# A change to a kernel

A Trainium2 kernel in Tile. Each change is traced through the code before it is run; then its result is given, and at the end why.

## The inputs

From the reference program:

~~~python
D_MODEL = 1024
BATCH = 1
SEQ = 512
DEPTH = 4
N_MIXERS = 3
GRID_W = 64
D_FF = -(-8 * D_MODEL // (3 * 256)) * 256
NORM_EPS = 1e-6
NEG_INF = -1e30
QBLK = 128
A_GROUPS = ((128, 1), (512, 4), (2048, 16))
A_NG = len(A_GROUPS)
A_HEAD_DIM = 64
A_HEADS = D_MODEL // A_HEAD_DIM
A_QKV = 3 * A_NG * A_HEADS * A_HEAD_DIM
B_HEAD_DIM = 128
B_HEADS = D_MODEL // B_HEAD_DIM
B_KV_HEADS = 2
B_ROPE_THETA = 10000.0
B_QKV = (B_HEADS + 2 * B_KV_HEADS) * B_HEAD_DIM
C_HEADS = 16
C_Q_LORA = 384
C_KV_LORA = 256
C_NOPE = 64
C_ROPE = 32
C_V = 64
C_ROPE_THETA = 10000.0
C_IN = C_Q_LORA + C_KV_LORA + C_ROPE
N_A = (DEPTH + 2) // 3
N_B = (DEPTH + 1) // 3
N_C = DEPTH // 3
kernel_name = 'hybrid_dilated_axial_mla_encoder'
_drawn_inputs = setup_inputs
def setup_inputs(seed: int = 0) -> dict:
    key = jax.random.key(seed)
    ks = jax.random.split(key, 20)
    f32 = jnp.float32
    def w(k, shape, fan_in):
        return jax.random.normal(k, shape, f32) * (fan_in ** -0.5)
    def g(k, shape):
        return 1.0 + 0.05 * jax.random.normal(k, shape, f32)
    return {
        'x': jax.random.normal(ks[0], (BATCH, SEQ, D_MODEL), f32),
        'norm_mix_pre': g(ks[1], (DEPTH, D_MODEL)),
        'norm_mix_post': g(ks[2], (DEPTH, D_MODEL)),
        'norm_ffn_pre': g(ks[3], (DEPTH, D_MODEL)),
        'norm_ffn_post': g(ks[4], (DEPTH, D_MODEL)),
        'ffn_wg': w(ks[5], (DEPTH, D_MODEL, D_FF), D_MODEL),
        'ffn_wu': w(ks[6], (DEPTH, D_MODEL, D_FF), D_MODEL),
        'ffn_wd': w(ks[7], (DEPTH, D_FF, D_MODEL), D_FF),
        'a_wqkv': w(ks[8], (N_A, D_MODEL, A_QKV), D_MODEL),
        'a_wo': w(ks[9], (N_A, A_HEADS * A_HEAD_DIM, D_MODEL), A_HEADS * A_HEAD_DIM),
        'b_wqkv': w(ks[10], (N_B, D_MODEL, B_QKV), D_MODEL),
        'b_qnorm': g(ks[11], (N_B, B_HEAD_DIM)),
        'b_knorm': g(ks[12], (N_B, B_HEAD_DIM)),
        'b_wo': w(ks[13], (N_B, B_HEADS * B_HEAD_DIM, D_MODEL), B_HEADS * B_HEAD_DIM),
        'c_win': w(ks[14], (N_C, D_MODEL, C_IN), D_MODEL),
        'c_qnorm': g(ks[15], (N_C, C_Q_LORA)),
        'c_kvnorm': g(ks[16], (N_C, C_KV_LORA)),
        'c_wuq': w(ks[17], (N_C, C_Q_LORA, C_HEADS * (C_NOPE + C_ROPE)), C_Q_LORA),
        'c_wukv': w(ks[18], (N_C, C_KV_LORA, C_HEADS * (C_NOPE + C_V)), C_KV_LORA),
        'c_wo': w(ks[19], (N_C, C_HEADS * C_V, D_MODEL), C_HEADS * C_V),
    }
def setup_inputs(seed=0):
    import zlib
    import numpy as np
    out = dict(_drawn_inputs(seed))
    spreads = {}
    factors = {'b_knorm': 2.848, 'c_qnorm': 8.0}
    for name, (base, spread) in spreads.items():
        noise = np.random.default_rng([zlib.crc32(name.encode()), seed]).standard_normal(out[name].shape)
        drawn = base * np.exp(spread * noise) if base else spread * noise
        out[name] = __import__('jax').numpy.asarray(drawn.astype(out[name].dtype))
    for name, factor in factors.items():
        out[name] = (out[name] * factor).astype(out[name].dtype)
    return out
~~~

## The kernel

This version passes the check below. Parts that the changes do not touch are left out, as marked.

~~~python
import math
from contextlib import ExitStack
import numpy as np
import concourse.bass as bass
import concourse.tile as tile
from concourse import mybir
from concourse.masks import make_identity
F32 = mybir.dt.float32
F32R = mybir.dt.float32r
AF = mybir.ActivationFunctionType
ALU = mybir.AluOpType
AX = mybir.AxisListType
P = 128
S = 512
D = 1024
NB = S // P
KD = D // P
# ... lines 18 to 25 left out
def _slope(g, h):
    n = A_NG * A_HEADS
    return float(np.float32(2.0 ** (-8.0 * (g * A_HEADS + h + 1) / n)))
def const_tables():
# ... lines 30 to 38 left out
    dist = np.concatenate([t0, t1, t2], axis=1)
# ... lines 40 to 43 left out
    t = np.arange(S)
    cs, sn = [], []
    for pos in (t // 64, t % 64):
        a = angles(pos, 64)
        c, s = np.cos(a), np.sin(a)
        cs += [c, c]
        sn += [-s, s]
    bcos = np.concatenate(cs, axis=1).astype(f)
# ... lines 52 to 56 left out
    sc = f(96.0 ** -0.5)
    cq = np.empty((P, S), f)
    cq[:64] = -sc
    cq[64:96] = -(ccos.T * sc)
    cq[96:] = -(csin.T * sc)
    return {
        "t_dist": dist,
# ... lines 64 to 68 left out
class Filler:
    def __init__(self, gen, done):
        self.gen, self.done, self.credit = gen, done, 0.0
    def step(self):
        c = next(self.gen, None)
        if c is None or c == "wait":
            self.credit = 0.0
            return False
        self.credit -= c
        return True
    def run(self, us):
        self.credit += us
        while self.credit > 0 and self.step():
            pass
    def until(self, key):
        while key not in self.done and self.step():
            pass
class Net:
    def __init__(self, ctx, tc, a):
        self.tc, self.nc, self.a = tc, tc.nc, a
# ... lines 89 to 95 stand in the diff
        self.ident = self.base.tile([P, P], F32, name="ident")
        make_identity(nc, self.ident)
        self.mhalf = self.base.tile([P, 8], F32, name="mhalf")
        nc.vector.memset(self.mhalf, -0.5)
        self.h = [self.base.tile([P, D], F32, name=f"h{t}") for t in range(NB)]
        self.yh = self.base.tile([P, KD, S + 64], F32R, name="yh")
        self.yl = self.base.tile([P, KD, S + 64], F32R, name="yl")
        self.n = 0
    def uid(self, s):
        self.n += 1
        return f"{s}_{self.n}"
    def bank(self, tag):
        return self.ps.tile([P, 512], F32, tag=tag, name=self.uid("ps" + tag))
    def split(self, hi, lo, src, eng=None):
        nc = self.nc
        nc.scalar.activation(hi, src, AF.Copy)
        (eng or nc.vector).tensor_tensor(lo, src, hi.bitcast(F32), op=ALU.subtract)
    def wtiles(self):
        raw = self.wp.tile([P, 1024], F32, tag="raw", name=self.uid("raw"), bufs=3)
        hi = self.wp.tile([P, 1024], F32R, tag="whi", name=self.uid("whi"))
        lo = self.wp.tile([P, 1024], F32R, tag="wlo", name=self.uid("wlo"))
        return raw, hi, lo
    def wload(self, src, shape):
        n = int(np.prod(shape))
        raw, hi, lo = self.wtiles()
        names = "abc"[: len(shape)]
        view = lambda x: x[:, :n].rearrange(
            f"p ({' '.join(names)}) -> p {' '.join(names)}", **dict(zip(names, shape)))
        self.nc.sync.dma_start(out=view(raw), in_=src)
        for c in (slice(0, n // 2), slice(n // 2, n)):
            self.split(hi[:, c], lo[:, c], raw[:, c])
        return view(hi), view(lo)
    def mm3(self, out, sh, sl, mh, ml, start, stop):
        nc = self.nc
        nc.tensor.matmul(out, sh, mh, start=start, stop=False)
        nc.tensor.matmul(out, sh, ml, start=False, stop=False)
        nc.tensor.matmul(out, sl, mh, start=False, stop=stop)
    def gain(self, row, pool, tag):
        g = pool.tile([P, D], F32, tag=tag, name=self.uid("gain"), bufs=1)
        self.nc.gpsimd.dma_start(out=g, in_=row.partition_broadcast(P))
        return g
    def rstd(self, ss, n, count):
        nc = self.nc
        v = self.small.tile([P, 8], F32, tag="var", name=self.uid("var"))
        nc.vector.tensor_scalar(v[:, :n], ss, 1.0 / count, EPS, op0=ALU.mult, op1=ALU.add)
        r = self.small.tile([P, 8], F32, tag="rstd", name=self.uid("rstd"))
        nc.gpsimd.tensor_tensor(r[:, :n], v[:, :n], self.mhalf[:, :n], op=ALU.pow)
        return r
    def pre_norm(self, t, gain):
# ... lines 145 to 148 left out
        for c in hv:
            ss.append(self.small.tile([P, 1], F32, tag="ss", name=self.uid("ss")))
# ... lines 151 to 153 left out
        v = self.small.tile([P, 1], F32, tag="v0", name=self.uid("v0"))
# ... lines 155 to 166 left out
    def norm_t(self, t, yn, wrap):
        for i, tag in enumerate(("p", "o")):
# ... lines 169 to 172 left out
            src = pt.rearrange("p (k t) -> p k t", k=4)
            ks = slice(4 * i, 4 * i + 4)
# ... lines 175 to 180 left out
        for _ in range(min(n, len(self.pending))):
            self.pending.pop(0)()
    def rows_out(self, yp, stat, nf, w, acc_in, final, late=None, R=3):
        nc = self.nc
        npair = nf // 2
        v0 = {}
# ... lines 187 to 194 left out
        def evac(t, half, bank):
# ... lines 196 to 205 left out
            src = bank
            if acc_in:
                nc.vector.tensor_tensor(y, bank, y, op=ALU.add)
                src = y
# ... lines 210 to 222 left out
        def one(bank, f, t, wt):
            sh, sl = stat(f)
            tb = slice(t * P, (t + 1) * P)
# ... lines 226 to 229 left out
        ws, banks = {}, {}
        if late is None:
            banks = {t: self.bank("aass"[t]) for t in range(NB)}
            for pr in range(npair):
                wt = load(0, pr)
# ... lines 235 to 255 left out
        banks = {t: self.bank("popo"[t]) for t in range(NB)}
        cut = npair - R if final is not None else npair
        for pr in range(cut):
            wt = load(1, pr)
# ... lines 260 to 281 left out
    def ffn(self, i, final):
        nc, tc = self.nc, self.tc
        wg, wu, wd = self.a["ffn_wg"][i], self.a["ffn_wu"][i], self.a["ffn_wd"][i]
        with ExitStack() as es:
            hp = es.enter_context(tc.tile_pool(name=self.uid("hp"), bufs=13, reuse_waits="tile"))
            yp = es.enter_context(tc.tile_pool(name=self.uid("yp"), bufs=1, reuse_waits="tile"))
            hT = {}
            def gate_up(fp):
                wt = {}
                def load(m):
                    w = (wg, wu)[m]
                    wt[m] = [self.wload(w[kk * 512:(kk + 1) * 512, fp * 256:(fp + 1) * 256]
                                        .rearrange("(k p) f -> p k f", p=P), (4, 256)) for kk in range(2)]
                def mm(m, j, ms):
                    for k in range(KD):
                        wh, wl = wt[m][k // 4]
                        self.mm3(bk[m][j][:, ms], wh[:, k % 4, j * P:(j + 1) * P], wl[:, k % 4, j * P:(j + 1) * P],
                                 self.yh[:, k, ms], self.yl[:, k, ms], k == 0, k == KD - 1)
                bk = [[self.bank(t) for t in ("a", "s")], [self.bank(t) for t in ("p", "o")]]
                if fp == 0:
                    self.flush(len(self.pending) - 2)
                    load(0)
                    mm(0, 0, slice(0, 256))
                    mm(0, 1, slice(0, 256))
                    self.flush(1)
                    load(1)
                    mm(1, 0, slice(0, 256))
                    self.flush(1)
                    mm(1, 1, slice(0, 256))
                    for m in range(2):
                        for j in range(2):
                            mm(m, j, slice(256, 512))
                else:
                    for m in range(2):
                        load(m)
                        for j in range(2):
                            mm(m, j, slice(0, 512))
                for j in range(2):
                    f = 2 * fp + j
                    sg = yp.tile([P, 512], F32, tag="sg", name=self.uid("sg"), bufs=2)
                    nc.scalar.activation(sg, bk[0][j], AF.Silu)
                    nc.vector.tensor_tensor(sg, sg, bk[1][j], op=ALU.mult)
                    ht = hp.tile([P, 2, 512], F32R, tag="hT", name=self.uid("hT"))
                    self.split(ht[:, 0, :], ht[:, 1, :], sg)
                    hT[f] = ht
            c1 = 12
            stat = lambda c: lambda f: (hT[c + f][:, 0, :], hT[c + f][:, 1, :])
            for fp in range(c1 // 2):
                gate_up(fp)
            acc = [yp.tile([P, D], F32, tag=f"y{t}", name=self.uid("y")) for t in range(NB)]
            for _ in self.rows_out(yp, stat(0), c1, wd[:c1 * P, :], acc, None):
                pass
            for fp in range(c1 // 2, NF // 2):
                gate_up(fp)
            for _ in self.rows_out(yp, stat(c1), NF - c1, wd[c1 * P:, :], acc, final):
                pass
    def mixer_a(self, j, final):
# ... lines 339 to 465 stand in the diff
            for i in range(2):
# ... lines 467 to 544 stand in the diff
            banks[g, s] = self.bank("aass"[n])
            for k in range(KD):
                qk_mm(banks[g, s], wts[g, s], slice(0, 256), k)
            self.flush(1)
# ... lines 549 to 604 stand in the diff
        nc = self.nc
        units = [(h, b) for h in heads for b in range(NB)]
        pr, ob, pt = {}, {}, {}
        def scores(h, b):
            q, k, v, vc, dst = get(h)
            qs = slice(b * P, (b + 1) * P)
            sp = self.bank("s")
            self.mm3(sp, q[0][:, qs], q[1][:, qs], k[0], k[1], True, True)
            m = self.small.tile([P, 1], F32, tag="m", name=self.uid("m"))
            nc.vector.tensor_reduce(m, sp, axis=AX.X, op=ALU.min)
            x = ap.tile([P, S], F32, tag="pr", name=self.uid("pr"), bufs=4 if G == 1 else 3)
            l = self.small.tile([P, 1], F32, tag="l", name=self.uid("l"))
            nc.scalar.activation(x, sp, AF.Exp, bias=m, scale=-1.0, accum_out=l)
            r = self.small.tile([P, 1], F32, tag="r", name=self.uid("r"))
            nc.vector.reciprocal(r, l)
            nc.gpsimd.tensor_scalar(x, x, r, 1.0, op0=ALU.mult, op1=ALU.mult)
            pr[h, b] = x
        def transposes(h, b):
            x = pr.pop((h, b))
            tp = self.bank("p")
            for c in range(NB):
                nc.tensor.transpose(tp[:, c * P:(c + 1) * P], x[:, c * P:(c + 1) * P], self.ident)
            i = b % G
            if i == 0:
                pt[h, b // G] = [ap.tile([P, NB, G * P], F32R, tag=f"pt{n}", name=self.uid("pt"), bufs=4 if G == 1 else 3)
                                 for n in range(2)]
            t = pt[h, b // G]
            qs = slice(i * P, (i + 1) * P)
            self.split(t[0][:, :, qs], t[1][:, :, qs], tp.rearrange("p (c q) -> p c q", c=NB))
        def values(h, b):
            if b % G != G - 1:
                return
            q, k, v, vc, dst = get(h)
            t = pt.pop((h, b // G))
            if b == G - 1:
                ob[h] = self.bank("o")
            qs = slice((b // G) * G * P, (b + 1) * P)
            for c in range(NB):
                self.mm3(ob[h][:M, qs], v[0][:, c, vc], v[1][:, c, vc], t[0][:, c, :], t[1][:, c, :],
                         c == 0, c == NB - 1)
            if b == NB - 1:
                self.split(dst[0], dst[1], ob.pop(h)[:M, :])
                self.odone.add(h)
        for n in range(len(units) + lv):
            if n < len(units):
                before(*units[n])
# ... lines 651 to 657 left out
    def mixer_tail(self, eo, es, w, final, ready, before_last=None, src=None):
        holder = {}
        def late():
            if before_last:
                before_last()
            es.close()
            holder["yp"] = eo.enter_context(self.tc.tile_pool(name=self.uid("yp"), bufs=1, reuse_waits="tile"))
        class YP:
            def tile(self, *a, **k):
                return holder["yp"].tile(*a, **k)
        def stat(f):
            assert ready(f), f
            return src(f) if src else (self.yh[:, f, :S], self.yl[:, f, :S])
        return Filler(self.rows_out(YP(), stat, KD, w, None, final, late), set())
    def mixer_b(self, j, final):
        nc, tc = self.nc, self.tc
        w = self.a["b_wqkv"][j]
        yh, yl = self.yh, self.yl
        eo = ExitStack()
        qo = eo.enter_context(tc.tile_pool(name=self.uid("bqo"), bufs=1, reuse_waits="tile"))
        qT = [qo.tile([P, 8, S], F32R, name=self.uid("qT")) for _ in range(2)]
        es = eo.enter_context(ExitStack())
        qp = es.enter_context(tc.tile_pool(name=self.uid("bqk"), bufs=1, reuse_waits="tile"))
        ap = es.enter_context(tc.tile_pool(name=self.uid("bpr"), bufs=2, reuse_waits="tile"))
# ... lines 682 to 685 left out
        for nm, src in (("c", "t_bcos"), ("s", "t_bsin")):
# ... lines 687 to 690 left out
        kpool = kp.enter_context(tc.tile_pool(name=self.uid("bk"), bufs=1, reuse_waits="tile"))
        for who, src, sc in (("k", "b_knorm", 1.0), ("q", "b_qnorm", -(P ** -0.5))):
# ... lines 693 to 704 left out
        def rope(bk, n, t, who, dst, d0):
# ... lines 706 to 711 left out
            xn = ap.tile([P, 4, P], F32, tag="xn", name=self.uid("xn"))[:, :n, :]
            nc.vector.tensor_tensor(xn, x, r[:, :n].unsqueeze(2).to_broadcast([P, n, P]), op=ALU.mult)
            xs = ap.tile([P, 4, P], F32, tag="xs", name=self.uid("xs"), bufs=1)[:, :n, :]
            x5 = xn.rearrange("p h (a s f) -> p h a s f", a=2, s=2)
            o5 = xs.rearrange("p h (a s f) -> p h a s f", a=2, s=2)
            st = tabs[who, "s"][:, t, :].rearrange("p (a s f) -> p a s f", a=2, s=2)
# ... lines 718 to 724 left out
            def tr():
                tp = self.bank("p")
# ... lines 727 to 732 left out
        done = set()
        def chunk(ci):
            c0 = (1024, 0, 512)[ci]
            wt = [self.wload(w[kk * 256:(kk + 1) * 256, c0:c0 + 512].rearrange("(k p) f -> p k f", p=P),
                             (2, 512)) for kk in range(4)]
            trs = []
            for t in range(NB):
                bk = self.bank("a")
                tb = slice(t * P, (t + 1) * P)
                for k in range(KD):
                    wh, wl = wt[k // 2]
# ... lines 744 to 765 left out
        ap2 = es.enter_context(tc.tile_pool(name=self.uid("bat"), bufs=2, reuse_waits="tile"))
        q0 = Filler(chunk(1), done)
# ... lines 768 to 770 left out
        self.odone = set()
# ... lines 772 to 775 left out
        wo = self.mixer_tail(eo, es, self.a["b_wo"][j], final, lambda f: f in self.odone,
                             src=lambda f: (qT[0][:, f, :], qT[1][:, f, :]))
# ... lines 778 to 788 left out
    def mixer_c(self, j, final):
# ... lines 790 to 792 left out
        yh, yl = self.yh, self.yl
        eo = ExitStack()
        es = eo.enter_context(ExitStack())
        cp = es.enter_context(tc.tile_pool(name=self.uid("cc"), bufs=1, reuse_waits="tile"))
        ap = es.enter_context(tc.tile_pool(name=self.uid("ca"), bufs=2, reuse_waits="tile"))
# ... lines 798 to 804 left out
        for k0, nm, n in ((0, "c_qnorm", 384), (3, "c_kvnorm", 256)):
# ... lines 806 to 818 left out
                xs = ap.tile([P, 32], F32, tag="xs", name=self.uid("xs"))
# ... lines 820 to 836 left out
        def chunk(ci):
            c0, n, kk = ((384, 288, 3), (0, 384, 2))[ci]
            wt = {}
# ... lines 840 to 843 left out
            for t in range(NB):
                bk = self.bank("a")
                tb = slice(t * P, (t + 1) * P)
                for k in range(KD):
                    wh, wl = wt[k - k % kk]
# ... lines 849 to 860 left out
        for _ in range(2):
            next(g)
            self.flush(1)
        for _ in g:
# ... lines 865 to 872 left out
        for _ in g:
# ... lines 874 to 876 left out
        done = set()
        def proj_kv(p):
            if p % 2 == 0:
                u = p // 2
                raw, hi, lo = self.wtiles()
                rv = raw.rearrange("p (k h c e) -> p k c h e", k=2, h=4, c=2)
# ... lines 883 to 892 left out
                for tp_ in range(2):
                    bk = self.bank("a")
                    for i in range(2):
                        t = 2 * tp_ + i
                        tb = slice(t * P, (t + 1) * P)
# ... lines 898 to 901 left out
                    src = bk.rearrange("p (c x e) -> p x c e", c=2, x=2)
# ... lines 903 to 916 left out
        def proj_q(p):
            raw, hi, lo = self.wtiles()
            rv = raw[:, :576].rearrange("p (k h e) -> p k h e", k=3, h=2)
# ... lines 920 to 937 left out
        for _ in proj_kv(0):
            pass
        rest.pop(0)()
        for _ in proj_q(0):
            pass
        def filler():
            for p in range(1, 8):
                while self.cstep < 8 * (p - 1):
                    yield "wait"
                yield from proj_kv(p)
                yield from proj_q(p)
        fill = Filler(filler(), done)
        self.cstep = 0
        fill.run(1.0)
        self.odone = set()
        def get(h):
            p, hh = divmod(h, 2)
            rows = slice(hh * 64, hh * 64 + 64)
            return (qT[h], kT[(p % 2) * 2 + hh], vq[p], rows, (yh[rows, p, :S], yl[rows, p, :S]))
        wo = self.mixer_tail(eo, es, a["c_wo"][j], final, lambda f: 2 * f + 1 in self.odone)
        def before(h, b):
            if b == 0:
                fill.until(h)
        def each(n, half):
            self.cstep = n + 1
            if n < 56:
                fill.run(0.42)
            elif n < 64:
                if n == 56:
                    fill.run(1e9)
                wo.run(0.5)
        self.dense(ap, range(C_HEADS), get, 64, 1, before, each)
        wo.run(1e9)
        eo.close()
    def run(self, stages):
        nc, a = self.nc, self.a
        self.dram = None
        for t in range(NB):
            nc.sync.dma_start(out=self.h[t], in_=a["x"][t * P:(t + 1) * P, :])
        def pre(st):
            kind, j, i = st
            return a["norm_ffn_pre" if kind == "F" else "norm_mix_pre"][i]
        def post(st):
            kind, j, i = st
            return a["norm_ffn_post" if kind == "F" else "norm_mix_post"][i]
        wrap = stages[0][0] == "A"
        self.pending = []
        with self.tc.tile_pool(name="gp", bufs=1, reuse_waits="tile") as gp:
            g = self.gain(pre(stages[0]), gp, "gpre")
            for t in range(NB):
                self.pending.append(lambda t=t, yn=self.pre_norm(t, g): self.norm_t(t, yn, wrap))
        for n, st in enumerate(stages):
            nxt = stages[n + 1] if n + 1 < len(stages) else None
            final = (post(st), pre(nxt) if nxt else None, bool(nxt) and nxt[0] == "A")
            kind, j, i = st
            run = {"F": self.ffn, "A": self.mixer_a, "B": self.mixer_b, "C": self.mixer_c}[kind]
            with ExitStack() as es:
                if kind in MANUAL:
                    es.enter_context(self.tc.manual_schedule(engines={mybir.EngineType.PE}))
                run(i if kind == "F" else j, final)
MANUAL = "AF"
STAGES = [("A", 0, 0), ("F", 0, 0), ("B", 0, 1), ("F", 0, 1), ("C", 0, 2), ("F", 0, 2), ("A", 1, 3), ("F", 0, 3)]
def net_kernel(tc, a, stages=STAGES):
# ... lines 1001 to 1007 stand in the diff
        "c_wukv", "c_wo"]
def kernel(**inputs):
    import concourse.bacc as bacc
    from concourse.bass_utils import run_bass_kernel_spmd
    nc = bacc.Bacc("TRN2", target_bir_lowering=False, num_devices=1)
    arrays = {n: np.ascontiguousarray(inputs[n]) for n in _INS}
    arrays["x"] = arrays["x"].reshape(S, D)
    arrays.update(const_tables())
    aps = {}
    for n, v in arrays.items():
        aps[n] = nc.dram_tensor(n, v.shape, mybir.dt.from_np(v.dtype), kind="ExternalInput").ap()
    aps["out"] = nc.dram_tensor("out", (S, D), F32, kind="ExternalOutput").ap()
    with tile.TileContext(nc, schedule_with_timeline_sim=True) as tc:
        net_kernel(tc, aps)
    r = run_bass_kernel_spmd(nc, [arrays], core_ids=[0])
    return r.results[0]["out"].reshape(1, S, D)
~~~

## The check

Each version is built for the chip and then run in the instruction-level simulator with its race detector on. The run must end, and the outputs must be finite and agree with the reference within bounds. A version can fail by a data race, a semaphore race, a deadlock, NaN or inf, wrong values, a read of memory that it has not written, or a refusal by the build. The simulator fills memory that was never written with NaN and refuses most reads of bytes that still belong to an earlier tile. Tile gives a tile its slot at its first write; tiles of one tag take their slots in the order in which the code first writes them, while other ready work may be reordered; a deadlock over slots is found when the kernel is built.

## Change 1, to the kernel above

~~~diff
--- before.py
+++ after.py
@@ -89,7 +89,7 @@
         nc = self.nc
         pool = lambda name, bufs, **k: ctx.enter_context(tc.tile_pool(name=name, bufs=bufs, **k))
         self.base = pool("base", 1)
-        self.wp = pool("wp", 5)
+        self.wp = pool("wp", 4)
         self.work = pool("work", 2)
         self.small = pool("small", 5)
         self.ps = pool("ps", 2, space=bass.MemoryType.PSUM)
@@ -339,127 +339,179 @@
         nc, tc = self.nc, self.tc
         w = self.a["a_wqkv"][j]
         yh, yl = self.yh, self.yl
-        scr = self.scr
         eo = ExitStack()
-        op = eo.enter_context(tc.tile_pool(name=self.uid("aot"), bufs=8, reuse_waits="tile"))
+        op = eo.enter_context(tc.tile_pool(name=self.uid("aot"), bufs=7, reuse_waits="tile"))
         es = eo.enter_context(ExitStack())
-        ap = es.enter_context(tc.tile_pool(name=self.uid("aat"), bufs=2, reuse_waits="tile"))
-        dist = ap.tile([P, 512], F32, tag="dist", name=self.uid("dist"), bufs=1)
+        ap = es.enter_context(tc.tile_pool(name=self.uid("aat"), bufs=1, reuse_waits="tile"))
+        dist = ap.tile([P, 512], F32, name=self.uid("dist"))
         nc.gpsimd.dma_start(out=dist, in_=self.a["t_dist"])
-        vt, qk, oT = {}, {}, {}
+        kd = [[ap.tile([P, NB, 2, P], F32R, name=self.uid("kd")) for _ in range(2)] for _ in range(2)]
+        for hh in range(2):
+            for x in kd[hh]:
+                for g in range(2):
+                    nc.gpsimd.memset(x[g * 64:g * 64 + 64, :, 1 - g, :].bitcast(F32), 0.0)
+        st, oT = {}, {}
         done = set()
-        def proj_v(u):
-            tiles = []
-            for _ in range(2):
-                v0 = ap.tile([P, NB, P], F32, tag="v0", name=self.uid("v0"), bufs=3)
-                v12 = ap.tile([P, 4, 2, P], F32, tag="v12", name=self.uid("v12"), bufs=3)
-                tiles.append((v0, v12))
-            for g in range(3):
-                c0 = 2 * 3072 + g * 1024 + u * 256
-                wt = [self.wload(w[kk * 512:(kk + 1) * 512, c0:c0 + 256]
-                                 .rearrange("(k p) f -> p k f", p=P), (4, 256)) for kk in range(2)]
-                for cp in range(2):
-                    bk = self.bank("a")
-                    for ci in range(2):
-                        c = 2 * cp + ci
-                        tb = slice(64 + c * P, 192 + c * P) if g == 0 else slice(c, S, 4)
-                        for k in range(KD):
-                            wh, wl = wt[k // 4]
-                            self.mm3(bk[:, ci * 256:(ci + 1) * 256], yh[:, k, tb], yl[:, k, tb],
-                                     wh[:, k % 4, :], wl[:, k % 4, :], k == 0, k == KD - 1)
-                            if k % 2:
-                                yield 0.65
-                    src = bk.rearrange("p (c x e) -> p x c e", c=2, x=2)
-                    for x in range(2):
-                        v0, v12 = tiles[x]
-                        dst = v0[:, 2 * cp:2 * cp + 2, :] if g == 0 else v12[:, 2 * cp:2 * cp + 2, g - 1, :]
-                        nc.scalar.activation(dst, src[:, x], AF.Copy)
-            vt[2 * u], vt[2 * u + 1] = tiles
-            done.add(("v", u))
+        self.odone = set()
+        self.unit = -1
+        new = lambda tag, shape, dt=F32R, bufs=1: ap.tile(shape, dt, tag=tag, name=self.uid(tag), bufs=bufs)
+        def wait(n):
+            while self.unit < n:
+                yield "wait"
+        def vproj(wt, tiles, tok):
+            for cp in range(2):
+                bk = self.bank("a")
+                for ci in range(2):
+                    tb = tok(2 * cp + ci)
+                    for k in range(KD):
+                        wh, wl = wt[k // 4]
+                        self.mm3(bk[:, ci * 256:(ci + 1) * 256], yh[:, k, tb], yl[:, k, tb],
+                                 wh[:, k % 4, :], wl[:, k % 4, :], k == 0, k == KD - 1)
+                        if k % 2:
+                            yield 0.65
+                t = tiles(cp)
+                cs = slice(2 * cp, 2 * cp + 2)
+                self.split(t[0][:, cs, :], t[1][:, cs, :], bk.rearrange("p (c e) -> p c e", c=2))
+        def proj_v0(u):
+            c0 = 2 * 3072 + u * 256
+            wt = [self.wload(w[kk * 512:(kk + 1) * 512, c0:c0 + 256]
+                             .rearrange("(k p) f -> p k f", p=P), (4, 256)) for kk in range(2)]
+            def tiles(cp):
+                if cp == 0:
+                    st["v0"] = [new(f"v0{i}", [P, NB, 256]) for i in range(2)]
+                return st["v0"]
+            g = vproj(wt, tiles, lambda c: slice(64 + c * P, 192 + c * P))
+            yield from gated(g, 8, 16 * u - 3)
+            done.add(("v0", u))
+        def proj_v12(p):
+            c0 = 2 * 3072 + 1024
+            wt = []
+            for kk in range(2):
+                raw, hi, lo = self.wtiles()
+                rv = raw.rearrange("p (k g c) -> p k g c", k=4, g=2)
+                for g in range(2):
+                    cg = c0 + g * 1024 + p * P
+                    nc.sync.dma_start(out=rv[:, :, g, :], in_=w[kk * 512:(kk + 1) * 512, cg:cg + P]
+                                      .rearrange("(k p) c -> p k c", p=P))
+                for c in (slice(0, 512), slice(512, 1024)):
+                    self.split(hi[:, c], lo[:, c], raw[:, c])
+                wt.append([x.rearrange("p (k f) -> p k f", k=4) for x in (hi, lo)])
+            def tiles(cp):
+                if cp == 0:
+                    st["v12"] = [new(f"v12{i}", [P, NB, 256]) for i in range(2)]
+                return st["v12"]
+            g = vproj(wt, tiles, lambda c: slice(c, S, 4))
+            yield from gated(g, 8, 8 * p + 1)
+            done.add(("v12", p))
+        def gated(gen, n, unit):
+            for i, c in enumerate(gen):
+                yield c
+                if i == n - 1:
+                    yield from wait(unit)
         def qk_load(g, s, p):
             c0 = s * 3072 + g * 1024 + p * P
             return self.wload(w[:, c0:c0 + P].rearrange("(k p) f -> p k f", p=P), (8, P))
         def qk_mm(bk, wt, ms, k):
             self.mm3(bk[:, ms], wt[0][:, k, :], wt[1][:, k, :], yh[:, k, ms], yl[:, k, ms], k == 0, k == KD - 1)
-        def qk_tiles(p):
-            q0 = ap.tile([P, S], F32, tag="q0", name=self.uid("q0"))
-            k0 = ap.tile([P, S], F32, tag="k0", name=self.uid("k0"))
-            q12 = ap.tile([P, 2, S], F32, tag="q12", name=self.uid("q12"))
-            k12 = ap.tile([P, 2, S], F32, tag="k12", name=self.uid("k12"))
-            qk[p] = (q0, k0, q12, k12)
-        def qk_evac(bk, g, s, p):
-            q0, k0, q12, k12 = qk[p]
-            if g == 0:
-                dst, src = (q0, k0)[s], bk
-            else:
-                dst = (q12, k12)[s][:, g - 1, :].rearrange("p (r l) -> p r l", r=4)
-                src = bk.rearrange("p (l r) -> p r l", r=4)
-            if s == 0:
-                nc.scalar.activation(dst, src, AF.Copy, scale=-0.125)
-            else:
-                nc.vector.tensor_copy(dst, src)
-        def proj_qk(p):
-            qk_tiles(p)
-            for g in range(3):
+        lower, upper = slice(0, 64), slice(64, P)
+        def lo_scaled(out, src, hi):
+            nc.vector.scalar_tensor_tensor(out, src, -0.125, hi.bitcast(F32), op0=ALU.mult, op1=ALU.subtract)
+        def qk_evac(bk, g, s):
+            for hh in range(2):
+                src = bk[hh * 64:hh * 64 + 64]
+                if g == 0 and s == 0:
+                    q = st["q", hh] = new(f"q{hh}", [P, S])
+                    nc.scalar.activation(q[lower], src, AF.Copy, scale=-0.125)
+                    lo_scaled(q[upper], src, q[lower])
+                elif g == 0:
+                    kh, kl = st["k", hh] = new(f"kh{hh}", [P, S]), new(f"kl{hh}", [P, S])
+                    nc.scalar.activation(kh[lower], src, AF.Copy)
+                    nc.scalar.activation(kh[upper], src, AF.Copy)
+                    nc.vector.tensor_tensor(kl[lower], src, kh[lower].bitcast(F32), op=ALU.subtract)
+                    nc.gpsimd.tensor_copy(kl[upper], kl[lower].bitcast(F32))
+                else:
+                    rows = (lower, upper)[g - 1]
+                    src = src.rearrange("p (l r) -> p r l", r=4)
+                    if s == 0:
+                        if g == 1:
+                            st["y", hh] = [new(f"y{hh}{i}", [P, S]) for i in range(2)]
+                        h, l = [x[rows].rearrange("p (r l) -> p r l", r=4) for x in st["y", hh]]
+                        nc.scalar.activation(h, src, AF.Copy, scale=-0.125)
+                        lo_scaled(l, src, h)
+                    else:
+                        self.split(kd[hh][0][rows, :, g - 1, :], kd[hh][1][rows, :, g - 1, :], src)
+        def proj_qk(p, g, s, unit):
+            wt = qk_load(g, s, p)
+            bk = self.bank("a")
+            for k in range(KD):
+                qk_mm(bk, wt, slice(0, S), k)
+                yield 0.65
+            yield from wait(unit)
+            qk_evac(bk, g, s)
+        def filler():
+            yield from proj_v0(0)
+            yield from proj_v12(0)
+            for p in range(1, 8):
                 for s in range(2):
-                    wt = qk_load(g, s, p)
-                    bk = self.bank("a")
-                    for k in range(KD):
-                        qk_mm(bk, wt, slice(0, S), k)
-                        yield 0.65
-                    qk_evac(bk, g, s, p)
-            done.add(("qk", p))
-        def filler():
-            yield from proj_v(0)
-            for p in range(1, 8):
-                yield from proj_qk(p)
+                    yield from proj_qk(p, 0, s, 8 * p - 5)
+                done.add(("x", p))
                 if p % 2 == 0:
-                    yield from proj_v(p // 2)
+                    yield from proj_v0(p // 2)
+                for g in (1, 2):
+                    for s in range(2):
+                        yield from proj_qk(p, g, s, 8 * p - 1)
+                done.add(("yz", p))
+                yield from proj_v12(p)
         def scores(p, hh, bp):
-            q0, k0, q12, k12 = qk[p]
             hd = 2 * p + hh
-            rows = slice(hh * 64, hh * 64 + 64)
             if hh == 0 and bp == 0:
-                st["ox", p] = ap.tile([P, 4, 132], F32, tag="ox", name=self.uid("ox"), bufs=1)
-                st["ml", p] = ap.tile([P, 2, 2, NB], F32, tag="ml", name=self.uid("ml"))
-            ox, ml = st["ox", p], st["ml", p]
-            if bp == 0:
-                bias = ap.tile([P, 512], F32, tag="bias", name=self.uid("bias"), bufs=1)
-                for c, g in ((slice(0, 256), 0), (slice(256, 384), 1), (slice(384, 512), 2)):
-                    nc.gpsimd.tensor_scalar(bias[:, c], dist[:, c], _slope(g, hd), 1.0, op0=ALU.mult, op1=ALU.mult)
-                st["bias"] = bias
+                st["xs", p] = ap.tile([P, NB, 4], F32, tag="xs", name=self.uid("xs"), bufs=2)
+                st["ml", p] = ap.tile([P, 2, 2, NB], F32, tag="ml", name=self.uid("ml"), bufs=2)
+            xs, ml = st["xs", p], st["ml", p]
+            if bp % 2 == 0:
+                bias = st["bias"] = new("bias", [P, 256], F32, 2)
+                parts = ((slice(0, 256), 0),) if bp == 0 else ((slice(0, 128), 1), (slice(128, 256), 2))
+                for c, g in parts:
+                    nc.gpsimd.tensor_scalar(bias[:, c], dist[:, (256 if bp else 0):][:, c], _slope(g, hd), 1.0,
+                                            op0=ALU.mult, op1=ALU.mult)
             bias = st["bias"]
             sp = self.bank("s")
-            pp = ap.tile([P, 2, 256], F32, tag="p", name=self.uid("p"), bufs=3)
+            pp = new("p", [P, 2, 256], F32, 3)
             todo = []
             for i in range(2):
                 b = 2 * (bp % 2) + i
+                qs = slice(b * P, (b + 1) * P)
                 if bp < 2:
                     lo, hi = (64 if b == 0 else 0), (192 if b == 3 else 256)
-                    ks = b * P - 64
-                    nc.tensor.matmul(sp[:, i * 256 + lo:i * 256 + hi], q0[rows, b * P:(b + 1) * P],
-                                     k0[rows, ks + lo:ks + hi], start=True, stop=True)
+                    ks = slice(b * P - 64 + lo, b * P - 64 + hi)
+                    out = sp[:, i * 256 + lo:i * 256 + hi]
+                    q, (kh, kl) = st["q", hh], st["k", hh]
+                    nc.tensor.matmul(out, q[:, qs], kh[:, ks], start=True, stop=False)
+                    nc.tensor.matmul(out, q[:, qs], kl[:, ks], start=False, stop=True)
                     m, l = ml[:, 0, hh, b:b + 1], ml[:, 1, hh, b:b + 1]
-                    bi = bias[:, lo:hi]
                     if lo:
                         nc.gpsimd.memset(pp[:, i, :lo], 0.0)
                     if hi < 256:
                         nc.gpsimd.memset(pp[:, i, hi:], 0.0)
                 else:
                     lo, hi = 0, 256
-                    for g in range(2):
-                        nc.tensor.matmul(sp[:, i * 256 + g * P:i * 256 + (g + 1) * P],
-                                         q12[rows, g, b * P:(b + 1) * P],
-                                         k12[rows, g, b * P:(b + 1) * P], start=True, stop=True)
-                    m, l = ox[:, b, 128 + hh:129 + hh], ox[:, b, 130 + hh:131 + hh]
-                    bi = bias[:, 256:]
-                todo.append((pp[:, i, lo:hi], sp[:, i * 256 + lo:i * 256 + hi], bi, m, l))
+                    out = sp[:, i * 256:(i + 1) * 256]
+                    q, k = st["y", hh], [x[:, b].rearrange("p g l -> p (g l)") for x in kd[hh]]
+                    self.mm3(out, q[0][:, qs], q[1][:, qs], k[0], k[1], True, True)
+                    m, l = xs[:, b, hh:hh + 1], xs[:, b, 2 + hh:3 + hh]
+                todo.append((pp[:, i, lo:hi], out, bias[:, lo:hi], m, l))
             for pb, s_, bi, m, l in todo:
                 nc.vector.tensor_tensor_reduce(out=pb, in0=s_, in1=bi, scale=1.0, scalar=3.0e38,
                                                op0=ALU.add, op1=ALU.min, accum_out=m)
             for pb, s_, bi, m, l in todo:
                 nc.scalar.activation(pb, pb, AF.Exp, bias=m, scale=-1.0, accum_out=l)
             st["p", p, hh, bp] = pp
+            if hh == 1 and bp == 3:
+                sc = self.scr[p % 2]
+                nc.gpsimd.dma_start(out=sc.rearrange("(l r) c -> l r c", r=4), in_=xs)
+                xn = ap.tile([P, NB, 4], F32, tag="xn", name=self.uid("xn"), bufs=2)
+                nc.gpsimd.dma_start(out=xn, in_=sc.rearrange("(b p) c -> p b c", p=P))
+                st["xn", p] = xn
         def transposes(p, hh, bp):
             pp = st.pop(("p", p, hh, bp))
             tp = self.bank("p")
@@ -467,78 +519,74 @@
                 for c in range(2):
                     nc.tensor.transpose(tp[:, (2 * i + c) * P:(2 * i + c + 1) * P],
                                         pp[:, i, c * P:(c + 1) * P], self.ident)
-            pT = ap.tile([P, 512], F32, tag="pT", name=self.uid("pT"), bufs=3)
-            if bp % 2:
-                nc.vector.tensor_copy(pT, tp)
-            else:
-                nc.scalar.activation(pT, tp, AF.Copy)
+            pT = [new(f"pT{i}", [P, 512], F32R, 2) for i in range(2)]
+            self.split(pT[0], pT[1], tp)
             st["pT", p, hh, bp] = pT
         def values(p, hh, bp):
             pT = st.pop(("pT", p, hh, bp))
-            v0, v12 = vt[p]
-            vc = slice(hh * 64, hh * 64 + 64)
-            if bp == 0:
+            if bp % 2 == 0:
                 st["o"] = self.bank("o")
             out = st["o"]
             for i in range(2):
                 b = 2 * (bp % 2) + i
                 for c in range(2):
-                    rhs = v0[:, (b - 1 + c) % 4, vc] if bp < 2 else v12[:, b, c, vc]
-                    nc.tensor.matmul(out[:, (bp // 2) * 256 + b * 64:(bp // 2) * 256 + (b + 1) * 64],
-                                     pT[:, (2 * i + c) * P:(2 * i + c + 1) * P], rhs,
-                                     start=(c == 0), stop=(c == 1))
-            if bp < 3:
-                return
-            ox = st["ox", p]
-            nc.scalar.activation(ox[:, :, vc], out[:, 256:].rearrange("p (r e) -> p r e", r=4), AF.Copy)
-            if hh == 0:
-                st["on", p] = ap.tile([P, 2, NB, 64], F32, tag="on", name=self.uid("on"), bufs=1)
-            nc.vector.tensor_copy(st["on", p][:, hh], out[:, :256].rearrange("p (b e) -> p b e", b=4))
-            if hh == 1:
-                sc = scr[p % 2]
-                nc.gpsimd.dma_start(out=sc.rearrange("(l r) c -> l r c", r=4), in_=ox)
-                xn = ap.tile([P, NB, 132], F32, tag="xn", name=self.uid("xn"))
-                nc.gpsimd.dma_start(out=xn, in_=sc.rearrange("(b p) c -> p b c", p=P))
-                st["xn", p] = xn
-        def combine(p):
-            xn, ml, on = st.pop(("xn", p)), st.pop(("ml", p)), st.pop(("on", p))
-            st.pop(("ox", p))
-            mx = xn[:, :, 128:130].rearrange("p b h -> p h b")
-            lx = xn[:, :, 130:132].rearrange("p b h -> p h b")
+                    if bp < 2:
+                        v, kb, e0 = st["v0"], (b - 1 + c) % 4, (p % 2) * P
+                    else:
+                        v, kb, e0 = st["v12"], b, c * P
+                    ec = slice(e0 + hh * 64, e0 + hh * 64 + 64)
+                    pc = slice((2 * i + c) * P, (2 * i + c + 1) * P)
+                    self.mm3(out[:64, b * P:(b + 1) * P], v[0][:, kb, ec], v[1][:, kb, ec],
+                             pT[0][:, pc], pT[1][:, pc], c == 0, c == 1)
+            rows = slice(hh * 64, hh * 64 + 64)
+            if bp == 1:
+                if hh == 0:
+                    oT[p] = op.tile([P, S], F32, tag="ot", name=self.uid("ot"))
+                nc.scalar.activation(oT[p][rows], out[:64], AF.Copy)
+            if bp == 3:
+                if hh == 0:
+                    st["op", p] = new("op", [P, S], F32)
+                nc.scalar.activation(st["op", p][rows].rearrange("p (l r) -> p l r", r=4),
+                                     out[:64].rearrange("p (r l) -> p l r", r=4), AF.Copy)
+        def weigh(p):
+            xn, ml = st.pop(("xn", p)), st.pop(("ml", p))
+            mx = xn[:, :, 0:2].rearrange("p b h -> p h b")
+            lx = xn[:, :, 2:4].rearrange("p b h -> p h b")
             sm = lambda s, sh: self.small.tile(sh, F32, tag=s, name=self.uid(s), bufs=2)
             mm = sm("mm", [P, 2, NB])
             nc.vector.tensor_tensor(mm, ml[:, 0], mx, op=ALU.min)
             dd = sm("dd", [P, 2, 2, NB])
-            nc.vector.tensor_tensor(dd[:, 0], mm, ml[:, 0], op=ALU.subtract)
-            nc.vector.tensor_tensor(dd[:, 1], mm, mx, op=ALU.subtract)
+            nc.vector.tensor_tensor(dd[:, :, 0], mm, ml[:, 0], op=ALU.subtract)
+            nc.vector.tensor_tensor(dd[:, :, 1], mm, mx, op=ALU.subtract)
             nc.scalar.activation(dd, dd, AF.Exp)
             tt = sm("tt", [P, 2, 2, NB])
-            nc.vector.tensor_tensor(tt[:, 0], dd[:, 0], ml[:, 1], op=ALU.mult)
-            nc.vector.tensor_tensor(tt[:, 1], dd[:, 1], lx, op=ALU.mult)
+            nc.vector.tensor_tensor(tt[:, 0], dd[:, :, 0], ml[:, 1], op=ALU.mult)
+            nc.vector.tensor_tensor(tt[:, 1], dd[:, :, 1], lx, op=ALU.mult)
             nc.vector.tensor_tensor(mm, tt[:, 0], tt[:, 1], op=ALU.add)
             nc.vector.reciprocal(mm, mm)
-            nc.vector.tensor_tensor(dd[:, 0], dd[:, 0], mm, op=ALU.mult)
-            nc.vector.tensor_tensor(dd[:, 1], dd[:, 1], mm, op=ALU.mult)
-            bc = lambda x: x.unsqueeze(3).to_broadcast([P, 2, NB, 64])
-            nc.vector.tensor_tensor(on, on, bc(dd[:, 0]), op=ALU.mult)
-            xo = xn[:, :, :128].rearrange("p b (h e) -> p h b e", h=2)
-            nc.vector.tensor_tensor(xo, xo, bc(dd[:, 1]), op=ALU.mult)
-            nc.vector.tensor_tensor(xo, xo, on, op=ALU.add)
-            st["xo", p] = xn
-        def o_transposes(p):
-            xn = st.pop(("xo", p))
+            nc.vector.tensor_tensor(dd, dd, mm.unsqueeze(2).to_broadcast([P, 2, 2, NB]), op=ALU.mult)
+            st["dd", p] = dd
+        def spread(p):
+            dd = st.pop(("dd", p))
             tp = self.bank("p")
-            for b in range(NB):
-                nc.tensor.transpose(tp[:, b * P:(b + 1) * P], xn[:, b, :128], self.ident)
-            if p < 7:
-                oT[p] = op.tile([P, S], F32, tag="ot", name=self.uid("ot"))
-                nc.scalar.activation(oT[p], tp, AF.Copy)
-            else:
-                self.split(yh[:, p, :S], yl[:, p, :S], tp)
-                self.odone.add(p)
-        st = {}
+            nc.tensor.transpose(tp[:16, :P], dd.rearrange("p h s b -> p (h s b)"), self.ident)
+            wr = self.small.tile([16, P], F32, tag="wr", name=self.uid("wr"), bufs=1)
+            nc.scalar.activation(wr, tp[:16, :P], AF.Copy)
+            wd = self.scw[p % 2]
+            nc.gpsimd.dma_start(out=wd, in_=wr)
+            wb = st["wb", p] = new("wb", [P, 2, S], F32)
+            for hh in range(2):
+                nc.gpsimd.dma_start(out=wb[hh * 64:hh * 64 + 64].rearrange("p s t -> p (s t)"),
+                                    in_=wd[hh * 8:hh * 8 + 8, :].rearrange("r c -> (r c)").partition_broadcast(64))
+        def combine(p):
+            wb, o, x = st.pop(("wb", p)), oT[p], st.pop(("op", p))
+            nc.gpsimd.tensor_tensor(x, x, wb[:, 1], op=ALU.mult)
+            nc.vector.tensor_tensor(o, o, wb[:, 0], op=ALU.mult)
+            nc.vector.tensor_tensor(o, o, x, op=ALU.add)
+        def out_split(p):
+            self.split(yh[:, p, :S], yl[:, p, :S], oT[p])
+            self.odone.add(p)
         self.flush(len(self.pending) - 2)
-        qk_tiles(0)
         banks, wts = {}, {}
         for n, (g, s) in enumerate(((0, 0), (0, 1), (1, 0), (1, 1))):
             wts[g, s] = qk_load(g, s, 0)
@@ -549,56 +597,62 @@
         for g, s in banks:
             for k in range(KD):
                 qk_mm(banks[g, s], wts[g, s], slice(256, S), k)
-            qk_evac(banks[g, s], g, s, 0)
+            qk_evac(banks[g, s], g, s)
         for s in range(2):
             wt = qk_load(2, s, 0)
             bk = self.bank("a")
             for k in range(KD):
                 qk_mm(bk, wt, slice(0, S), k)
-            qk_evac(bk, 2, s, 0)
-        done.add(("qk", 0))
+            qk_evac(bk, 2, s)
+        done.update((("x", 0), ("yz", 0)))
         fill = Filler(filler(), done)
         fill.run(6.0)
-        units = [(p, hh, bp) for p in range(8) for hh in range(2) for bp in range(4)]
+        units = [(p, hh, 2 * ph + i) for p in range(8) for ph in range(2) for hh in range(2) for i in range(2)]
         wo = None
+        def last():
+            combine(7)
+            out_split(7)
         for n in range(len(units) + 2):
             p, rem = divmod(n, 8)
+            if n == 60:
+                fill.run(1e9)
+                for q in range(6):
+                    out_split(q)
+                wo = self.mixer_tail(eo, es, self.a["a_wo"][j], final, lambda f: f in self.odone, last)
             if n < len(units):
-                fill.until(("qk", p))
+                if rem in (0, 4):
+                    fill.until((("x", "yz")[rem // 4], p))
                 scores(*units[n])
-            if p < 7:
-                per = (31.1 if p % 2 == 0 else 62.3) / 8
-                if p == 0:
-                    per += 31.1 / 8
-                part = per / 3
+                self.unit = n
+            if n >= 60:
+                part = 0.7
+            elif rem < 4:
+                part = (31.0 / 4 if p else 22.0 / 4) / 3
             else:
-                if wo is None:
-                    fill.run(1e9)
-                    for q in range(6):
-                        self.split(yh[:, q, :S], yl[:, q, :S], oT[q])
-                    self.odone = set(range(6))
-                    wo = self.mixer_tail(eo, es, self.a["a_wo"][j], final, lambda f: f in self.odone,
-                                         lambda: o_transposes(7))
-                part = 0.3
-            cur = fill if p < 7 else wo
+                part = (10.4 if p % 2 == 0 else 20.8) / 4 / 3
+            cur = wo or fill
             cur.run(part)
             if 1 <= n <= len(units):
                 transposes(*units[n - 1])
             cur.run(part)
             if n >= 2:
                 u = units[n - 2]
-                if u[1] == 0 and u[2] == 0:
-                    fill.until(("v", u[0] // 2))
+                if u[1] == 0 and u[2] in (0, 2):
+                    fill.until(("v0", u[0] // 2) if u[2] == 0 else ("v12", u[0]))
                 values(*u)
-            if rem == 4 and p > 0:
-                combine(p - 1)
-            if rem == 5 and p > 0:
-                o_transposes(p - 1)
-                if p == 7:
-                    self.split(yh[:, 6, :S], yl[:, 6, :S], oT[6])
-                    self.odone.add(6)
+            if p > 0 and p < 8:
+                if rem == 1:
+                    weigh(p - 1)
+                if rem == 2:
+                    spread(p - 1)
+                if rem == 4:
+                    combine(p - 1)
+                    if p == 7:
+                        out_split(6)
             cur.run(part)
-        combine(7)
+        weigh(7)
+        wo.run(3.0)
+        spread(7)
         wo.run(1e9)
         eo.close()
     def dense(self, ap, heads, get, M, G, before, each, lt=3, lv=5):
@@ -1001,7 +1055,8 @@
     with ExitStack() as ctx:
         net = Net(ctx, tc, a)
         dp = ctx.enter_context(tc.tile_pool(name="dram", bufs=1, space=bass.MemoryType.DRAM))
-        net.scr = [dp.tile([S, 132], F32, name=f"scr{i}") for i in range(2)]
+        net.scr = [dp.tile([S, 4], F32, name=f"scr{i}") for i in range(2)]
+        net.scw = [dp.tile([16, P], F32, name=f"scw{i}") for i in range(2)]
         net.run(stages)
 _INS = ["x", "norm_mix_pre", "norm_mix_post", "norm_ffn_pre", "norm_ffn_post", "ffn_wg", "ffn_wu", "ffn_wd",
         "a_wqkv", "a_wo", "b_wqkv", "b_qnorm", "b_knorm", "b_wo", "c_win", "c_qnorm", "c_kvnorm", "c_wuq",
~~~

### Trace

1. Inventory, in diff order.
- `wp` goes from 5 to 4 buffers.
- `mixer_a`: `aot` 8→7 and `aat` 2→1 buffers. New `kd` tiles (four `[P,4,2,128]` F32R) are half zeroed by gpsimd.
- `proj_v` splits into `proj_v0`/`proj_v12`, with one slot each for `v00`/`v01` and `v120`/`v121`. The current pair is held in `st["v0"]` and `st["v12"]`, and `gated` waits on `self.unit`.
- `qk_evac` writes `q`, `kh`, `kl`, `y` and `kd`.
- `scores` uses F32R products and `xs`, a `[P,4,4]` tile with a DRAM round trip through `scr`.
- `transposes` splits `pT`. `values` writes `out[:64]` of bank "o" with V stationary.
- `weigh`, `spread` (DRAM `scw`) and `combine` replace the old combine.
- The unit order becomes (p, ph, hh, i), and the filler credits change.
- `scr` is now `[512,4]` and `scw` is `[16,128]`.

2. Do `kd` and `y` leave unwritten rows? For g=0 the memset covers rows 0–63, slot 1; for g=1 it covers rows 64–127, slot 0. The splits write rows 0–63 slot 0 and rows 64–127 slot 1, so the tile is full. `y` gets its lower rows at g=1 and its upper rows at g=2, both before bp=2. Covered.

3. Group 0 product: `q` holds hi over lo, `kh` holds hi twice, and `kl` holds lo twice. Two matmuls give all four products. `ks` runs 0..128 for b=0 and 320..512 for b=3, inside 512. `lo_scaled` reads one PSUM and one SBUF tensor, so the rule on two SBUF inputs in different quadrants is not touched. `kl[upper]` is a Pool copy across partitions; its producer is VectorE, which Tile orders.

4. Accumulation in bank "o": per b, six matmuls with `start` on the first only. A start clears the bank's written-bits in its quadrants, but each b's group is finished before the next begins. The Trainium skill's page "PSUM — Partial Sum Buffer" says only bits are cleared and data stays. Safe. The same holds for `sp`.

5. Gates on single-slot operands. `self.unit = n` is set right after `scores(*units[n])`. For `q`/`k`, unit 8p-5 is the last bp<2 scores of p-1, already emitted when the gate opens. For `y`/`kd`, unit 8p-1 is likewise already emitted. These two gates are correct.

6. The V gates protect `values`, which runs for unit n-2 late in iteration n. Last use of `v0` for u-1: p=2u-1, hh=1, bp=1, unit 16u-5, emitted at n=16u-3. The gate `gated(g, 8, 16 * u - 3)` opens when `self.unit` becomes 16u-3. Two `cur.run(part)` calls stand between that and `values(*u)`. Can the filler pass the gate there? That depends on the credits, so count for u=1 (gate 13).

7. Filler steps, each costing 0.65: v0(0) 1–16, v12(0) 17–32, qk(1,0,·) 33–48, four qk of p=1 49–80, v12(1) 81–96, qk(2,0,·) 97–112, first half of v0(1) 113–120. Step 121 tests the gate and then calls `tiles(0)`.

8. Cumulative credit. `fill.run(6.0)` gives 6.0. n=0..3 adds 22.0, giving 28.0. n=4..7 adds 10.4, giving 38.4. n=8..11 adds 31.0, giving 69.4. n=12 adds 5.2, giving 74.6 (115 steps). At n=13, part = 20.8/12 = 1.733. The first run reaches 76.33, 118 steps. The second reaches 78.067; 120 steps cost 78.0, so credit is 0.067 > 0 and step 121 is taken.

9. Does a "wait" reset the credit earlier?
- Gate 1 (step 25) is met at n=1; n=0 ends at 18 steps.
- Gate 3 (step 41) is met at n=3; n=2 ends at 35.
- Gate 7 (step 57): n=6 ends at 35.8, which is 56 steps, so it is met at n=7.
- Gate 9 (step 89) is met at n=10.
- Gate 11 (step 105) is met at n=11; n=10 ends at 95.
- Gate 13 (step 121): n=12 ends at 115.

No reset occurs. Every `fill.until` key on the way is already done: "x",0 and "yz",0 before the filler starts, "x",1 at step 49, "yz",1 at step 81, "v12",0 at step 33, "v0",0 at step 17. `until` would also charge credit, so the sum stands.

10. So at n=13, in the second run, `st["v0"] = [new(...)...]` rebinds the name, and the split writes chunks 0 and 1 (`cs = slice(0, 2)`) of the new tiles. Next the code runs `values(*units[11])`: p=1, hh=1, bp=1. It takes `v = st["v0"]`, with b=2 → kb 1,2 and b=3 → kb 2,3. Chunks 2 and 3 of the new tile are written only at step 129. Its `fill.until` does not help: bp=1 is not in `(0, 2)`.

11. What lies in those bytes? The tag has one slot, so the new tile takes the old one's slot at its first write. Chunks 2 and 3 still hold u=0's data, which belong to the earlier tile, and the simulator refuses such a read. Chunk 1 already holds u=1's values, wrong for p=1. Tile tracks the new handle, so no dependency restores the old tile. PE is under `manual_schedule`, so the emitted order of matmuls stays.

12. Is it instead a slot deadlock? The new tile's write needs the old tile's last accessor, unit 10's values at n=12, and projection matmuls already issued. Nothing circular.

13. `v12` gate 8p+1 has the same off-by-one. For p=1, step 89 falls at n=10, after unit 7's values at n=9, so it misses there.

14. Remaining places. `ml`, `xs` and `xn` have two slots, and `weigh(p-1)` runs at rem 1, before p+1's tiles. `dd` is `[P,h,s,b]`; its transpose gives 16 rows, row hh*8+s*4+b, matching `wd[hh*8:hh*8+8]` and `wb[:, s]`. `combine` follows at rem 4. `last()` splits yh[7] before `stat(7)`. The `aot` tiles number 8 over 7 slots: oT[7] is first written at n=59 (unit 57), while the splits of oT[0..5] are emitted at n=60; they need only earlier work and PE instructions already emitted, since yh must be free of projections, but `fill.run(1e9)` at n=60 comes after values at n=59. Would PE stall there? oT[p] for p=7 needs oT[0] released, whose reader `out_split(0)` overwrites yh[0], read by projections of p=7. Those end with v12(7), which `fill.until(("v12", 7))` forces only at n=62. The writer of oT[7] is at unit 59, emitted at n=61, since the allocation sits under `bp == 1` with hh=0: unit 57, n=59. Its ScalarE copy waits for the split, which waits for PE projections emitted at n=60. ScalarE is not manually ordered, so whether this closes a cycle is not settled by the printed lines. The space total cannot be formed.

15. Weighing: step 10 is fixed by trace-time arithmetic, so it holds on every schedule. Step 14's slot question is open and would surface at build if real. The forecast is that the simulator refuses the read of V chunks 2 and 3 at unit 11 as bytes still belonging to the earlier `v0` tile.

Verdict before the run: it reads memory that it has not written, or goes out of bounds (chance of passing: 6 in 100).

### Result

The version read memory that it had not written, or went out of bounds.

~~~text
RuntimeError: Attempt to read data for sbuf tensor v00_262_1800 (id: 210) accessed memory that's potentially conflicting with
  - v00_90_646 (line 357, 
~~~

## Trying a fix

Steps 6 to 10 found it: gate `16 * u - 3` opens before unit 11's `values`. The refused read is through `v00_262_1800`, over bytes still belonging to `v00_90_646`, the earlier `v00` tile. The message is cut after "line 357". Step 13's V12 gate has the same slip.

~~~diff
--- before.py
+++ after.py
@@ -382,5 +382,5 @@
                 return st["v0"]
             g = vproj(wt, tiles, lambda c: slice(64 + c * P, 192 + c * P))
-            yield from gated(g, 8, 16 * u - 3)
+            yield from gated(g, 8, 16 * u - 2)
             done.add(("v0", u))
         def proj_v12(p):
@@ -402,5 +402,5 @@
                 return st["v12"]
             g = vproj(wt, tiles, lambda c: slice(c, S, 4))
-            yield from gated(g, 8, 8 * p + 1)
+            yield from gated(g, 8, 8 * p + 2)
             done.add(("v12", p))
         def gated(gen, n, unit):
~~~

The last old V0 read is emitted at n=16u-3 and the last old V12 read at n=8p+1, so both rebinds now follow them. The new tiles are first needed at n=16u+2 and n=8p+6, and `fill.until` can finish them there. No tile grows, so space is unchanged. The remaining risk is a later fault or wrong values in the combine, which the stop may have hidden; the `aot` reuse looks acyclic because every projection precedes the next wait on bank "o". Chance of passing: 87 in 100.

The patched version passed the check.

The pass confirms that the moved gates let the run end with agreeing outputs; the patched version was not run on a chip. The patch cures the fault. It gives up the overlap of filler work that could cross a gate one iteration earlier; every part of the change stays. The `v12` hunk was not tested alone. By the printed credits the filler reaches each `v12` gate after the first only at iteration 8p+2, so the old gate 8p+1 never let a rebind in early. That hunk makes the gate right for any credits, and the `v0` hunk removes the reported read.

## Why change 1 failed

The rule is that a Python name rebound while the code is traced sends every later lookup to the new tile. Tile then orders those reads against the new tile's writes, and no dependency restores the old tile for them. This comes from the lookup `v = st["v0"]` in `values`.

Before the change, `vt[2 * u], vt[2 * u + 1] = tiles` kept the tiles under each pair's own key, so no later projection could redirect a reader.

A chip would be harmed (not run): chunk 1 already holds u=1's V, so the block b=2 gets wrong finite values.

The trace in hindsight. Steps 6 to 11 decided it: last reader at iteration 13, gate value 13, 120 steps costing 78.0 against 78.067. The recount gives the same figures.

Step 3 has a false range: for b=0, `lo` is 64 and `hi` is 256, so `ks` runs 0..192, not 0..128. It is still inside 512, so the verdict does not change.

Step 14 has three false statements. "The writer of oT[7] is at unit 59, emitted at n=61" is wrong for the first write, which takes the slot: the first writer is unit 57, at iteration 59, as the same step also says. "forces only at n=62" is wrong: `fill.run(1e9)` at iteration 60 would drain whatever is left of the filler, since `self.unit` is then 59 and the last gate is 57, or 58 in the patched version. "PE projections emitted at n=60" is wrong too: the filler has 528 steps costing 343.2, and the credit passes that within iteration 59, before `values` of unit 57, with or without the patch. All projections are therefore emitted before the first write of oT[7].

Its open doubt about eight `ot` tiles over seven slots is settled for the build and simulator: the patched version keeps those lines and passed.

To carry over. When a generator rebinds a single-slot tile behind a counter gate, compare the gate with the iteration in which the last reader is emitted, and check whether the counter is advanced and the generator run before that reader within the iteration.
